# A change to a kernel

A Trainium2 kernel in raw Bass. Each change is traced through the code before it is run; then its result is given, and at the end why.

## The inputs

From the reference program:

~~~python
D_MODEL = 1024
BATCH = 1
SEQ = 256
DEPTH = 2
MEM_LEN = 256
HEAD_DIM = 64
ROPE_THETA = 10000.0
NORM_EPS = 1e-6
BLOCK = 128
SWA_HEADS = 8
SWA_KV_HEADS = 2
SWA_WINDOW = 128
MLA_HEADS = 8
MLA_Q_RANK = 384
MLA_KV_RANK = 256
MLA_NOPE_DIM = 64
MLA_ROPE_DIM = 32
MLA_V_DIM = 64
A_Q = SWA_HEADS * HEAD_DIM
A_KV = SWA_KV_HEADS * HEAD_DIM
EVEN_IN = A_Q + 2 * A_KV + MLA_Q_RANK + MLA_KV_RANK + MLA_ROPE_DIM
EVEN_SPLITS = [A_Q, A_Q + A_KV, A_Q + 2 * A_KV, A_Q + 2 * A_KV + MLA_Q_RANK,
               A_Q + 2 * A_KV + MLA_Q_RANK + MLA_KV_RANK]
EVEN_OUT = SWA_HEADS * HEAD_DIM + MLA_HEADS * MLA_V_DIM
DIL_HEADS = D_MODEL // HEAD_DIM
DIL_PATTERNS = ((128, 1), (512, 4), (2048, 16))
X_HEADS = 4
X_HEAD_DIM = 128
FFN_HIDDEN = -(-8 * D_MODEL // (3 * 256)) * 256
GRID_W = 64
CTX_LEN = 256
EPS = 1e-6
POOL_WINDOWS = (2, 4, 8, 16)
POOL_GROUPS = 4
POOL_GROUP_DIM = D_MODEL // 16
POOL_WIDTH = POOL_GROUPS * POOL_GROUP_DIM
SGU_CHUNK = 128
SGU_HEADS = 4
NA_KH = 8
def setup_inputs(seed=0):
    out = dict(first_inputs(seed))
    for name, value in second_inputs(seed + 1).items():
        if name != "x":
            out[name + "_2"] = value
    return out
def setup_inputs(seed=0):
    import zlib
    import numpy as np
    out = dict(_drawn_inputs(seed))
    spreads = {}
    factors = {'l0_mix_norm': 8.0,
     'l0_sinks': 7.463,
     'l0_q_norm': 8.0,
     'l0_kv_norm': 8.0,
     'l0_x_norm': 8.0,
     'l0_mem_norm': 8.0,
     'l0_ffn_norm': 6.231,
     'l1_mix_norm': 8.0,
     'l1_x_norm': 8.0,
     'l1_mem_norm': 8.0,
     'l1_ffn_norm': 6.571,
     'ctx_2': 21.48,
     'pool_scale_2': 2.708,
     'na_rpb_2': 7.528,
     'c_ctx_2': 8.0}
    for name, (base, spread) in spreads.items():
        noise = np.random.default_rng([zlib.crc32(name.encode()), seed]).standard_normal(out[name].shape)
        drawn = base * np.exp(spread * noise) if base else spread * noise
        out[name] = jnp.asarray(drawn.astype(out[name].dtype))
    for name, factor in factors.items():
        out[name] = (out[name] * factor).astype(out[name].dtype)
    return out
~~~

## The kernel

This version passes the check below. Parts that the changes do not touch are left out, as marked.

~~~python
from contextlib import ExitStack
import numpy as np
import concourse.bass as bass
from concourse import mybir
F32 = mybir.dt.float32
F32R = mybir.dt.float32r
I32 = mybir.dt.int32
ACT = mybir.ActivationFunctionType
ALU = mybir.AluOpType
AX = mybir.AxisListType
P = 128
D = 1024
KD = D // P
S = 256
# ... lines 15 to 20 left out
BANK = 512
SLOT = 2048
RING, PIECE, NFULL = 2 * SLOT, 1024, 8
# ... lines 24 to 47 left out
def constants():
# ... lines 49 to 88 left out
    spread = np.zeros((P, 4, P))
# ... lines 90 to 113 left out
def build(nc, A, out):
    vcol = vec_columns()
    ctx = ExitStack()
    with ctx:
        def sb(name, shape, dt=F32):
            return ctx.enter_context(nc.sbuf_tensor(name, shape, dt))
        def sem(name):
            return ctx.enter_context(nc.semaphore(name))
# ... lines 122 to 124 left out
        RAW = sb("raw", [P, RING])
# ... lines 126 to 131 left out
        ROPE = sb("rope", [P, 4, S])
# ... lines 133 to 135 left out
        VEC = sb("vec", [P, 256])
        MODC = sb("mod", [P, 96, 2])
        MGAIN = sb("mgain", [P, 2, KD, 2])
        SILC = sb("silc", [P, KD, 32])
# ... lines 140 to 144 left out
        PSS = [ctx.enter_context(nc.psum_tensor(f"pss{i}", [P, BANK], F32)) for i in range(2)]
        PST = ctx.enter_context(nc.psum_tensor("pst", [P, BANK], F32))
        PSO = ctx.enter_context(nc.psum_tensor("pso", [P, BANK], F32))
# ... lines 148 to 155 left out
        ident, ones = const("ident"), const("ones")
        def view(t, base, shape, p0=0, p1=P):
            n = 1
            for x in t.shape[1:]:
                n *= x
            dims, step = [], 1
            for k in reversed(shape):
                dims.insert(0, [step, k])
                step *= k
            assert base + step <= n
            return bass.AP(tensor=t[:].tensor, offset=p0 * n + base, ap=[[n, p1 - p0]] + dims)
        TMP = view(PT, 2 * BANK, (2, BANK))
        def wk(base, *shape, **kw):
            return view(WK, base, shape, **kw)
# ... lines 170 to 193 left out
        q_t = lambda tiles, T: wk(0, tiles, T)
        k_t = lambda tiles, T: wk(2048, tiles, T)
        swa_k = wk(1024, 2, S)
        va = wk(1536, NB, P)
        kr = wk(1792, 1, S, p0=64, p1=96)
        kr_turned = wk(3328, 1, S, p0=64, p1=96)
        cq = wk(2048, 3, S)
        ckv = wk(2816, 2, S)
        sq_cq, sq_ckv = wk(3328, 3, S), view(BIAS, 2048, (2, S))
        mv = wk(2048, NB, 512)
        mq = wk(4352, MLA_H, S)
        mk = view(BIAS, 2048, (MLA_H, S))
        v_dil = wk(4096, NB, D)
        v_x = wk(3072, NB, 512)
        v_na = wk(4096, 2 * NB, 512)
        sq1 = wk(4352, KD, S)
        sq_x = view(BIAS, 0, (KD, S))
        sq2 = wk(0, KD, 2 * S)
        sq_ctx, sq_row = wk(0, KD, S), wk(1024, KD, S)
        sq_last = view(SM, 0, (KD, S))
        sq_half = (wk(0, KD, S), sq_last)
        pn = wk(0, 4, S)
        u_t = lambda T: wk(1024, 2, T)
        vs = wk(2048, 4, S)
        pool_a = wk(3072, NB, 4, S)
        po = wk(5120, 2, 2 * S)
        y_t = lambda T: wk(0, KD, T)
# ... lines 221 to 226 stand in the diff
        wpool = view(MASK, 1024, (2, P))
        ot = hr(0, 8, S)
# ... lines 229 to 233 left out
        order = []
        def kp(w):
            return w.rearrange("(k p) n -> p k n", p=P)
        def part(src, base, n, at=0):
            return (base, n, at, src)
        def unit(*parts, words=SLOT, split=True):
            order.append((split, words, parts))
        def full(w, cols=256):
# ... lines 242 to 254 stand in the diff
            n = FFN2 // P * T // 2048
            turns = [("in", 0)]
# ... lines 257 to 259 left out
        w = kp(A["l0_w_in"])
        unit(part(w[:, :, 0:256], 0, 256))
        unit(part(w[:, :, 256:512], 0, 256))
        unit(*[part(w[:, :, 512 + 64 * (i // 2):576 + 64 * (i // 2)], 0, 256, at=64 * i) for i in range(4)])
        unit(part(w[:, :, 640:768], 0, 160), part(w[:, :, 1408:1440], 0, 160, at=128), words=8 * 160)
        unit(part(w[:, :, 768:1024], 0, 256))
        unit(part(w[:, :, 1024:1152], 0, 128), words=8 * 128)
        unit(part(w[:, :, 1152:1408], 0, 256))
        unit(part(kp(A["l0_w_uq"])[:, :, 0:576], 0, 576), words=3 * 576)
        unit(part(kp(A["l0_w_uq"])[:, :, 576:768], 0, 192), words=3 * 192)
        unit(part(kp(A["l0_w_ukv"]), 0, 1024))
        for l in range(2):
            n = f"l{l}_"
            if l:
                full(A["l1_w_qkv"])
            modulation(MODS)
            full(A[n + "w_out"])
            w = kp(A[n + "w_xkv"])
            for c in (0, 256, 512):
                unit(part(w[:, :, c:c + 256], 0, 256))
            full(A[n + "w_xq"])
            unit(part(w[:, :, 768:1024], 0, 256))
            full(A[n + "w_xo"], 512)
            for kind, c in ffn_turns:
                first, tiles = FFN_CHUNKS[c]
                if kind == "in":
                    for m in range(first, first + tiles, 2):
                        for name in ("w_gate", "w_up"):
                            unit(part(kp(A[n + name])[:, :, P * m:P * m + 256], 0, 256))
                else:
                    for m in range(0, D, 256):
                        unit(part(kp(A[n + "w_down"])[:, first:first + tiles, m:m + 256], 0, 256), words=tiles * 256)
        BR = (("w_pool_out_2", 2), ("w_sgu_out_2", 2), ("w_attn_out_2", 4))
        for l in range(2):
            T = 2 * S if l == 0 else S
            w = kp(A["w_in_2"][l])
            for c in (0, 512, 256):
                unit(part(w[:, :, c:c + 256], 0, 256))
            for c in range(768, 2304, 256):
                unit(part(w[:, :, c:c + 256], 0, 256))
            if l == 0:
                modulation(MODS)
            for b, (name, kt) in enumerate(BR):
                for m in range(0, D, P):
                    unit(part(w[:, :, 2304 + b * D + m:2304 + b * D + m + P], 0, P),
                         part(kp(A[name][l])[:, :, m:m + P], 8 * P, P), words=(8 + kt) * P)
            full(A["w_o_2"][l])
            tiles = 2048 // T
            for kind, c in ffn2_turns(T):
                if kind == "in":
# ... lines 310 to 325 stand in the diff
        for i, u in enumerate(order):
            if u[0]:
                if i + 1 in ahead:
                    landing.append(i + 1)
                if nth + NSPLIT < len(split_ids):
                    landing.append(split_ids[nth + NSPLIT])
                nth += 1
            elif i not in ahead:
                landing.append(i)
        def cut(u):
            regions = {}
            for base, n, col, src in order[u][2]:
                regions.setdefault(base, []).append((n, col, src))
            pieces = []
            for base, parts in regions.items():
# ... lines 341 to 343 left out
                for k in range(0, kt, rows):
                    k1 = min(kt, k + rows)
                    pieces.append((base + k * n, (k1 - k) * n, [(n, col, src[:, k:k1, :]) for n, col, src in parts]))
            return pieces
        pieces, raw_at, landed, after, arrivals = {}, {}, {}, {}, []
        total, live, here = [0] * NFULL, [], 0
        for u in landing:
            pieces[u] = cut(u)
            for n, (_, words, parts) in enumerate(pieces[u]):
# ... lines 353 to 425 left out
        w_full = [sem(f"w_full{i}") for i in range(NFULL)]
# ... lines 427 to 431 left out
        cols_free = sem("cols_free")
# ... lines 433 to 456 left out
        o_full = sem("o_full")
        bn_done = sem("bn_done")
# ... lines 459 to 464 stand in the diff
        pad_zero = sem("pad_zero")
        out_sem, out_sem2 = sem("out_sem"), sem("out_sem2")
# ... lines 467 to 469 left out
        fin_root, fin_out, fin_half = sem("fin_root"), sem("fin_out"), sem("fin_half")
        split_free = {}
# ... lines 472 to 477 stand in the diff
            per = BANK // T
# ... lines 479 to 493 left out
        sin64, cos64, sin_mla, cos_mla = (table(lambda i: ROPE[:, i, :], i) for i in range(4))
# ... lines 495 to 514 left out
            turns[KD - 1] = list(range(min(n, KD - 2), KD))
            return turns
# ... lines 517 to 523 stand in the diff
                fence(pe, st)
            def take(kt, n, base=0):
                s = st["split"]
                assert order[st["unit"]][0]
                st["unit"] += 1
                st["split"] += 1
                pe.wait_ge(w_low, split_pieces[s])
                return view(WH, SLOT * (s % NSPLIT), (SLOT,)), view(WL, SLOT * (s % NSPLIT), (SLOT,))
# ... lines 532 to 545 left out
            def product(dst, triples):
                n = len(triples)
                for i, ((lh, ll), (rh, rl)) in enumerate(triples):
                    mm(dst, lh, rh, start=i == 0, stop=False)
                    mm(dst, lh, rl, start=False, stop=False)
# ... lines 551 to 600 left out
            def turned(w, cols, src, kt, T, M=P, ready=None):
                wh, wl = w
                def group(m):
                    return lambda b: [
                        (b[0:M, T * j:T * j + T],
                         [((wh[:, k, cols[i]:cols[i] + M], wl[:, k, cols[i]:cols[i] + M]),
                           (src.high[:, k, 0:T], src.low[:, k, 0:T])) for k in range(kt)])
                        for j, i in enumerate(m)]
                groups_of([group(m) for m in banks(len(cols), T)], ready)
# ... lines 610 to 628 left out
            def modulate(accs, cols):
                u, q = st["unit"], st["freed"]
                assert not order[u][0]
                st["unit"] += 1
                if q % 2 and st["pair"] < q // 2:
                    columns()
                if q % 2 == 0:
                    pair_bank[q // 2], cols_bank[q // 2] = accs[q // 2 % 2], cols
                if q > 1 and q % 2 == 0 and accs[0] is accs[1]:
                    pe.wait_ge(rows_copied, q // 2)
                c, rows = 256 * (q % 2), KD // len(pieces[u])
                for k in range(KD):
                    r, n = 32 * (k % 4), k // rows
                    if k % rows == 0:
                        pe.wait_ge(w_full[landed[u, n][0]], landed[u, n][1])
                    at = raw_at[u, n] + 256 * (k % rows)
                    ins = mm(pair_bank[q // 2][r:r + 32, c:c + 256], SILC[:, k, :], RAW[:, at:at + 256],
                             start=k < 4, stop=k >= 4)
                ins.then_inc(w_free, 1)
                st["freed"] += 1
                for n in range(len(pieces[u])):
                    raw_free[u, n] = (w_free, st["freed"])
            def columns():
                p = st["pair"]
                st["pair"] += 1
                pe.wait_ge(rows_copied, p + 1)
                if p:
                    pe.wait_ge(cols_free, p)
# ... lines 657 to 662 stand in the diff
            def mean_square(sq, nt, T):
                b, w = bank(), T // 4
                for k in range(nt):
                    st["sq"] += 1
                    pe.wait_ge(sq_done, st["sq"])
                    for j in range(4):
                        ins = mm(b[32 * j:32 * j + 32, 0:w], ones[:, 0:32], sq[:, k, w * j:w * j + w],
                                 start=k == 0, stop=k == nt - 1)
                ins.then_inc(acc_full, 1)
            def spread(T, at=0, dst=PST, to=None, column=False):
                w, sel = T // 4, const("spread")
                to = at if to is None else to
                st["spread"] += 1
                pe.wait_ge(root_done, st["spread"])
                for j in range(4):
                    ins = mm(dst[:, to + w * j:to + w * j + w], sel[:, P * j:P * j + P], RSTD[:, at:at + w],
                             start=True, stop=True)
                if column:
                    for j in range(4):
                        lo = w * (j % 2)
                        ins = mm(dst[lo:lo + w, T + j // 2:T + j // 2 + 1], RSTD[:, at:at + w], sel[:, P * j:P * j + 1],
# ... lines 684 to 698 left out
            def attention(tasks, mods=0, lead=None, tail=None, keys=None, ropes=None, late=None):
# ... lines 700 to 747 left out
                part = None
                for j in range(pairs + 2):
                    if 0 < j <= pairs:
                        turn(2 * j - 2)
                    if j + 1 < pairs:
# ... lines 753 to 755 left out
                        if j + 1 == late:
                            pe.wait_ge(rope_done, st["rope"])
# ... lines 758 to 763 left out
                    if j == pairs + 1 and tail is not None:
                        part = tail(stores)
# ... lines 766 to 776 left out
            def heads_product(stores):
                w, b = grid(take(KD, 256), KD, 256), bank()
                def part(lo, hi):
                    for k in range(lo, hi):
                        need(stores + k + 1)
                        for j in range(2):
                            c = slice(P * j, P * j + P)
                            dst, x = b[:, S * j:S * j + S], (ot.high[:, k, :], ot.low[:, k, :])
                            mm(dst, w[0][:, k, c], x[0], start=k == 0 and j == 0, stop=False)
                            mm(dst, w[0][:, k, c], x[1], start=False, stop=False)
                            ins = mm(dst, w[1][:, k, c], x[0], start=False, stop=k == KD - 1 and j == 1)
                    return ins
                def rest():
                    part(3, KD).then_inc(acc_full, 1)
# ... lines 791 to 813 left out
            def last_product(src, step):
                x, far = src.tokens(0, S), src.tokens(S, 2 * S)
                four = [P * j for j in range(4)]
                wa, a = grid(take(4, 512), 4, 512), st["split"] - 1
                turned(wa, four, x, 4, S)
# ... lines 819 to 825 stand in the diff
                for j in range(2):
                    c = slice(P * (2 + j), P * (3 + j))
                    ins = product(acc[:, S * j:S * j + S],
                                  [((wa[0][:, k, c], wa[1][:, k, c]), (far.high[:, k, :], far.low[:, k, :]))
                                   for k in range(4)])
                    if j == 0:
# ... lines 832 to 838 stand in the diff
                st["store"] += KD
                return lambda k: base + k + 1
# ... lines 841 to 859 left out
            spread(S)
            for l in range(2):
# ... lines 862 to 940 left out
                pe.wait_ge(cols_free, st["pair"])
# ... lines 942 to 979 left out
            for l in range(2):
                T = 2 * S if l == 0 else S
                blocks = list(range(T // P))
                if l == 0:
# ... lines 984 to 987 left out
                    wb, bb = grid(take(KD, 256), KD, 256), st["split"] - 1
# ... lines 989 to 1066 left out
                pe.wait_ge(cols_free, st["pair"])
                for src, kt in ((pot(T), 2), (sot(T), 2), (ot_na(T), 4)):
                    for m in range(KD):
                        if m:
                            need(st["store"])
                        if kt == 2 and len(gates) == 1:
                            w = gates[0]
                            gates.append(None)
                        else:
                            w = take(8, P)
                            turned(grid(w, 8, P), [0], at_pair, KD, T)
                        turned(grid(w, kt, P, base=8 * P), [0], src, kt, T)
# ... lines 1079 to 1086 left out
                spread(T)
# ... lines 1088 to 1090 left out
                if l == 0:
                    tables_free.append(st["split"] + 8)
# ... lines 1093 to 1099 stand in the diff
                            if l:
                                side_by_side(1, at_pair, ready=ready)
# ... lines 1102 to 1104 left out
                            step()
                        st["store"] += tiles * T // BANK
                        done[c] = st["store"]
                    else:
                        need(done[c])
                        cols = SLOT // tiles
                        last = l == 1 and (kind, c) == ffn2_turns(T)[-1]
                        if l == 0 and (kind, c) == ffn2_turns(T)[-1]:
                            last_product(hidden(c, T), step)
                            continue
                        for m in range(D // cols):
                            if l:
# ... lines 1117 to 1131 stand in the diff
            st = {"phase": 0, "rot": 0, "task": 0, "acc": 0}
            go = lambda: fence(pool, st)
            nc.gpsimd.memset(EPSC[:], EPS).then_inc(pad_zero, 1)
            nc.gpsimd.memset(SILC[:], 0.0).then_inc(pad_zero, 1)
            def skew():
# ... lines 1137 to 1139 left out
                for l in range(2):
                    pool.dma_start(lines[:, l, 48:79],
                                   A["na_rpb_2"][l].rearrange("h r c -> (h r) c")).then_inc(skew_w, 16)
# ... lines 1143 to 1148 left out
            def rope(raw, cosv, name):
                for g, r in zip(rotated[name], raw):
                    pool.wait_ge(acc_full, g + 1)
                    nc.gpsimd.tensor_tensor(r, r, cosv(r), ALU.mult).then_inc(rot_done, 1)
                    st["rot"] += 1
                    pool.wait_ge(rot_done, st["rot"])
            def attention(tasks, lead=None):
                slots, first = prob_slots(tasks), st["task"]
                for n, t in enumerate(tasks):
# ... lines 1158 to 1161 left out
                    nc.gpsimd.tensor_scalar(p, p, STAT[:, n % len(slots), 6:7], None, ALU.mult).then_inc(p_done, 1)
                st["task"] += len(tasks)
            def bias(l):
# ... lines 1165 to 1174 left out
                for i in range(NB * NA_H):
                    pool.wait_ge(w_low, split_pieces[bias_split[l] + i])
                    row = BIAS[:, i // NA_H, i % NA_H, :]
                    nc.gpsimd.tensor_tensor(row, row, win, ALU.add).then_inc(bias_done, 1)
# ... lines 1179 to 1195 left out
        def _(act):
# ... lines 1197 to 1212 left out
            def split_piece(s, n):
                u = split_ids[s]
                w0, nw, _ = pieces[u][n]
                act.wait_ge(w_full[landed[u, n][0]], landed[u, n][1])
                r = raw_at[u, n]
                nc.scalar.activation(WH[:, s % NSPLIT, w0:w0 + nw], RAW[:, r:r + nw], ACT.Copy).then_inc(w_high, 1)
# ... lines 1219 to 1261 left out
            def gained_highs(units, gain, n=4):
                nc.scalar.activation(SCRATCH[:, st["roots"] % 11:st["roots"] % 11 + 1], EPSC[:], ACT.Sqrt)
                st["roots"] += 1
                for u in range(units):
                    if u < units - 1:
                        split()
                    for i in range(n * u // units, n * (u + 1) // units):
# ... lines 1269 to 1271 left out
                        for k in tiles:
                            st["store"] += 1
                            nc.scalar.activation(at_pair.high[:, k, 0:S], XC[:, k, 0:S], ACT.Copy,
                                                 scale=VEC[:, gain + k:gain + k + 1]).then_inc(high_done, 1)
# ... lines 1276 to 1363 left out
            def modulation_rows(upto):
                while st["pair"] < upto:
                    p = st["pair"]
                    st["pair"] += 1
                    act.wait_ge(w_free, 2 * p + 2)
                    nc.scalar.activation(RSTD[:], pair_bank[p][:], ACT.Copy).then_inc(rows_copied, 1)
# ... lines 1370 to 1378 left out
            nc.scalar.activation(VEC[:, 128:244], b[:, 128:244], ACT.Copy).then_inc(free, 1)
# ... lines 1380 to 1385 left out
            for l in range(2):
                if l == 0:
# ... lines 1388 to 1395 left out
                    nc.scalar.activation(ROOTED, VEC[:, f:f + KD], ACT.Square).then_inc(gain_done, 1)
# ... lines 1397 to 1418 left out
                    nc.scalar.activation(ROPE[:], ROPE[:], ACT.Sin).then_inc(sin_done, 1)
# ... lines 1420 to 1534 left out
            for l in range(2):
# ... lines 1536 to 1603 left out
                residual_squares(4, sq2 if T == 2 * S else sq1, T)
                root(KD, T)
# ... lines 1606 to 1618 stand in the diff
                                    nc.scalar.activation(SM[:, st["sig"] % 2, S * j:S * j + S], b[:, S:2 * S],
                                                         ACT.Copy).then_inc(relu_done, 1)
                                st["sig"] += 1
                                highs([hidden(c, T).tiles(m, m + 2)])
                            for n in banks(2, T) if l == 0 else ():
# ... lines 1624 to 1628 left out
                                st["sig"] += 1
                                highs([hidden(c, T).tiles(m + n[0], m + n[-1] + 1)],
# ... lines 1631 to 1639 stand in the diff
                            st["roots"] += 1
                            for u in range(4):
# ... lines 1642 to 1648 left out
                            nc.scalar.activation(RCOL, RCOL, ACT.Sqrt, scale=1.0 / D, bias=EPSC[:]).then_inc(fin_root, 1)
# ... lines 1650 to 1655 left out
                        elif (kind, c) == ffn2_turns(T)[-1]:
                            nc.scalar.activation(SCRATCH[:, st["roots"] % 11:st["roots"] % 11 + 1], EPSC[:], ACT.Sqrt)
# ... lines 1658 to 1664 stand in the diff
                            st["acc"] = g + 1
                            root(KD, S)
# ... lines 1667 to 1675 left out
                            half_squares(1, g + 3, 4)
                            half_squares(1, g + 4, 6)
# ... lines 1678 to 1691 stand in the diff
            BIG = 3.0e38
            def link(ins):
# ... lines 1694 to 1703 left out
            def split_piece(s, n):
                u = split_ids[s]
                w0, nw, _ = pieces[u][n]
                done = split_pieces[s] - len(pieces[u]) + n + 1
                dve.wait_ge(w_high, done)
                r, c = raw_at[u, n], slice(w0, w0 + nw)
                V.tensor_tensor(WL[:, s % NSPLIT, c], RAW[:, r:r + nw], WH[:, s % NSPLIT, c].bitcast(F32),
                                ALU.subtract).then_inc(w_low, 1)
                raw_free[u, n] = (w_low, done)
# ... lines 1713 to 1750 left out
            def spreaded():
                st["spread"] += 1
                dve.wait_ge(spread_done, st["spread"])
# ... lines 1754 to 1759 left out
            def norm_tiles(src, dsts, T, gain, at=0, halfway=None, lead=None):
                k = 0
                for n, d in enumerate(dsts):
# ... lines 1763 to 1769 left out
                    for j in range(d.high.shape[1]):
                        ins = V.scalar_tensor_tensor(t[:, j, :], src[:, k, 0:T], VEC[:, gain + k:gain + k + 1],
                                                     PST[:, at:at + T], ALU.mult, ALU.mult)
                        k += 1
                    ins.then_inc(val_done, 1)
                    pending.append((i, d, None))
                flush()
            def gain_tiles(src, dsts, T, gain, at=0):
                k = 0
                for d in dsts:
                    i = room()
                    t = tmp_like(i, d.high)
                    for j in range(d.high.shape[1]):
                        ins = V.scalar_tensor_tensor(t[:, j, :], src[:, k, 0:T], VEC[:, gain + k:gain + k + 1],
                                                     PST[:, at:at + T], ALU.mult, ALU.mult)
                        k += 1
                    ins.then_inc(val_done, 1)
                    pending.append((i, d, None))
            def plain_norm(src, dst, gain=None, at=0):
                rstd(S, at)
                for k in range(KD):
                    if gain is None:
                        ins = V.tensor_tensor(dst[:, k, :], src[:, k, 0:S], PST[:, at:at + S], ALU.mult)
                    else:
                        ins = V.scalar_tensor_tensor(dst[:, k, :], src[:, k, 0:S], VEC[:, gain + k:gain + k + 1],
                                                     PST[:, at:at + S], ALU.mult, ALU.mult)
                link(ins)
# ... lines 1797 to 1803 stand in the diff
                for d in dsts:
                    i = room()
                    t = tmp_like(i, d.high)
                    parts = [(k + j, j, s) for j in range(d.high.shape[1]) for s in range(T // S)]
                    for kk, j, s in parts:
                        c, x = slice(S * s, S * s + S), slice(S * (s + s0), S * (s + s0) + S)
                        ins = V.scalar_tensor_tensor(t[:, j, c], XC[:, kk, x], MGAIN[:, which, kk, s + s0:s + s0 + 1],
                                                     PST[:, x], ALU.mult, ALU.mult)
                    ins.then_inc(val_done, 1)
                    pending.append((i, d, [(j, slice(S * s, S * s + S),
                                            MODC[:, 48 * l + 24 * which + kk, s + s0:s + s0 + 1]) for kk, j, s in parts]))
# ... lines 1815 to 1817 left out
            def mod_norm(l, which, T):
                rstd(T)
                mod_tiles(l, which, norm_chunks(T), T)
            def gained_low(m, gain):
                for k in m:
                    st["store"] += 1
                    dve.wait_ge(high_done, st["store"])
                    V.scalar_tensor_tensor(at_pair.low[:, k, 0:S], XC[:, k, 0:S], VEC[:, gain + k:gain + k + 1],
                                           at_pair.high[:, k, 0:S].bitcast(F32), ALU.mult, ALU.subtract)\
# ... lines 1827 to 1832 left out
            def times_row(dst, g, scale=1.0):
                dve.wait_ge(acc_full, g + 1)
                V.scalar_tensor_tensor(dst, PSACC[g % 4][:].rearrange("p (a n) -> p a n", a=2), scale, RROW2, ALU.mult,
                                       ALU.mult).then_inc(acc_free[g % 4], 1)
            def memory(l, lo=0, hi=4):
                gain = vcol[f"l{l}_mem_norm"]
                for n, d in list(enumerate(mem_chunks()))[lo:hi]:
                    i = room()
                    t = tmp_like(i, d.high)
                    for j in range(2):
                        k = 2 * n + j
                        ins = V.tensor_scalar(t[:, j, :], memn[:, k, :], VEC[:, gain + k:gain + k + 1], None, ALU.mult)
                    ins.then_inc(val_done, 1)
                    pending.append((i, d, None))
# ... lines 1847 to 1853 left out
            def modulation(upto):
                while st["mod"] < upto:
                    p = st["mod"]
                    st["mod"] += 1
                    dve.wait_ge(cols_full, p + 1)
                    bm = vcol["b_mod_2"] + 4 * p
                    bias = VEC[:, bm:bm + 4]
                    new = MODC[:, 4 * p:4 * p + 4, :]
                    parts = cols_bank[p][:].rearrange("p (c g r) -> p c r g", c=4, r=32)[:, :, 0:2, :]
                    V.tensor_reduce(new, parts, AX.X, ALU.add).then_inc(cols_free, 1)
# ... lines 1864 to 1869 stand in the diff
                dve.wait_ge(rope_done, st["turned"])
            def key_turned():
                b, free = bank()
                V.tensor_tensor(kr_turned[:, 0, :], b[64:96, 0:S], sin_mla(kr)[:, 0, :], ALU.mult).then_inc(free, 1)
                st["rot"] += 1
                own(free)
            def key_spread():
                rep = lambda a: bass.AP(tensor=a.tensor, offset=a.offset, ap=[list(a.ap[0]), [0, MLA_H], [1, S]])
                dve.wait_ge(rot_done, st["rot"])
                turned(V.tensor_tensor(mk[64:96, :, :], rep(kr), rep(kr_turned[:, 0, :]), ALU.add))
            def rope(raw, sinv):
                dve.wait_ge(stored, st["store"])
                for i, r in enumerate(raw):
# ... lines 1883 to 1887 left out
                    V.tensor_tensor(tmp, rot, sinv(r), ALU.mult).then_inc(free, 1)
# ... lines 1889 to 1891 left out
                    turned(V.tensor_tensor(r, r, tmp, ALU.add))
            def final_tiles(u):
# ... lines 1894 to 1896 left out
                for t in (1, 0):
# ... lines 1898 to 1900 left out
                    V.tensor_tensor(out_nat[:, t, c], OUT_T[t][u // 2][:, S * (u % 2):S * (u % 2) + S], out_gain[:, c],
                                    ALU.mult).then_inc(fin_y, 1)
# ... lines 1903 to 1938 left out
            def attention(tasks, mods=0, lead=None, both=False, between=()):
# ... lines 1940 to 1965 left out
                def inverse(n):
# ... lines 1967 to 1974 left out
                    if both:
                        p = slots[n % len(slots)][:, 0:S]
                        V.tensor_scalar(p, p, stat[:, 6:7], None, ALU.mult).then_inc(p_done, 1)
                    p, c = slots[n % len(slots)][:, S:2 * S], 5 + t["nq"]
                    V.tensor_scalar(p, p, stat[:, c:c + 1], None, ALU.mult).then_inc(p_done_dve, 1)
# ... lines 1980 to 2015 left out
            def angle(i):
# ... lines 2017 to 2031 left out
                if i == 3:
                    V.tensor_copy(STAT[:, 0, 0:1], ROPE[:, 0, 0:1]).then_inc(angles, 1)
            for k in range(KD):
                g = st["acc"] + k // 2
                dve.wait_ge(acc_free[g % 4], g // 4 + 1)
                V.tensor_tensor(sq_x[:, k, :], XC[:, k, 0:S], XC[:, k, 0:S], ALU.mult).then_inc(sq_done, 1)
            st["acc"] += 5
            for l in range(2):
# ... lines 2040 to 2122 left out
                for kind, c in ffn_turns:
                    tiles = FFN_CHUNKS[c][1]
                    if kind == "in":
                        for m in range(0, tiles, 2):
# ... lines 2127 to 2141 left out
                            V.tensor_tensor(TMP[:, i % 2, :].rearrange("p (a n) -> p a n", a=2), gate,
                                            b[:].rearrange("p (a n) -> p a n", a=2), ALU.mult).then_inc(free, 1)
# ... lines 2144 to 2173 left out
            for l in range(2):
# ... lines 2175 to 2193 left out
                for b in range(nb):
                    V.tensor_scalar(vs[:, b, :], vs[:, b, :], BN[:, b, 6:7], BN[:, b, 8:9], ALU.subtract,
                                    ALU.mult).then_inc(ln_done, 1)
# ... lines 2197 to 2210 left out
                for s in range(T // S):
# ... lines 2212 to 2215 left out
                    V.tensor_scalar(t[:, 1, :], b[:, S:2 * S], VEC[:, ps + 1:ps + 2], None, ALU.mult).then_inc(free, 1)
# ... lines 2217 to 2220 left out
                for s in range(T // S):
# ... lines 2222 to 2224 left out
                    V.tensor_tensor(TMP[:, i % 2, :].rearrange("p (a n) -> p a n", a=2),
                                    b[:, 0:BANK].rearrange("p (a n) -> p a n", a=2),
                                    u_t(T)[:, :, c], ALU.mult).then_inc(free, 1)
# ... lines 2228 to 2241 left out
                for b3 in range(3):
                    for m in range(KD):
# ... lines 2244 to 2255 left out
                        V.tensor_tensor(tmp if b3 else y, SM[:, i % 2, 0:T], b[:, 0:T], ALU.mult).then_inc(free, 1)
                        if b3:
                            own(free)
                            ins = V.tensor_tensor(y, y, tmp, ALU.add)
# ... lines 2260 to 2274 left out
                    if i < 3:
                        split()
# ... lines 2277 to 2292 stand in the diff
                                st["sig"] += 1
                                for j in range(2):
                                    b, free = bank()
                                    st["relu"] += 1
                                    dve.wait_ge(relu_done, st["relu"])
                                    half = s[:, S * j:S * j + S]
                                    V.tensor_tensor(half, half, b[:, 0:S], ALU.add).then_inc(free, 1)
                                    own(free)
                                V.scalar_tensor_tensor(TMP[:, i % 2, :], s, 0.0, s, ALU.max, ALU.mult)\
                                    .then_inc(val_done, 1)
                                pending.append((i, hidden(c, T).tiles(m, m + 2), None))
                                flush()
                            for n in banks(2, T) if l == 0 else ():
                                b, free = bank()
                                st["relu"] += 1
                                dve.wait_ge(relu_done, st["relu"])
                                i = room()
                                V.tensor_tensor(TMP[:, i % 2, :], SM[:, st["sig"] % 2, :], b[:], ALU.mult)\
                                    .then_inc(free, 1)
                                st["sig"] += 1
# ... lines 2313 to 2318 stand in the diff
                        nu = D * tiles // SLOT
                        nbk = 8 * T // BANK
                        last = l == 1 and (kind, c) == ffn2_turns(T)[-1]
                        if l == 0 and (kind, c) == ffn2_turns(T)[-1]:
                            singles = single_chunks()
# ... lines 2324 to 2331 stand in the diff
                            mod_tiles(1, 0, singles[0:2], S, hold=True)
                            residual_half(2, 48 * l + 40, 1)
                            mod_tiles(1, 0, singles[2:3], S, k=2, hold=True)
                            split()
# ... lines 2336 to 2341 stand in the diff
                            for m in banks(8, T)[i * nbk // nu:(i + 1) * nbk // nu]:
                                if l:
                                    residual_sums(m, 48 * l + 40)
                                else:
# ... lines 2346 to 2357 stand in the diff
            V.reciprocal(RCOL, RCOL).then_inc(fin_root, 1)
            dve.wait_ge(fin_root, 3)
            for j in range(2):
# ... lines 2361 to 2363 left out
                V.tensor_scalar(y, y, RCOL[:, 0:1], None, ALU.mult).then_inc(fin_half, 1)
            assert st["split"] == len(split_ids)
        @block.sync
        def _(sp):
            def rows(name):
                return A[name][0].rearrange("(b p) d -> p b d", p=P)
            def small_tables(l):
                sp.wait_ge(w_low, split_pieces[tables_free[l]])
                sp.wait_ge(pad_zero, 4 + l)
                sp.dma_start(raw_sgu, A["sgu_w_2"][l].rearrange("h p q -> p h q")).then_inc(sgu_in, 16)
                for g in range(4):
                    lo = 64 * (g % 2)
                    sp.dma_start(wpool[lo:lo + 64, g // 2, lo:lo + 64], A["w_pool_2"][l, g]).then_inc(b2_in, 16)
                sp.dma_start(sgu_b, A["sgu_b_2"][l:l + 1].rearrange("o h p -> o (h p)")).then_inc(b2_in, 16)
                sp.dma_start(pool_a, A["pool_m"].rearrange("p (b g t) -> p b g t", b=NB, g=4)).then_inc(b2_in, 16)
            sp.dma_start(nat[0], rows("x")).then_inc(x_in, 16)
            for at, i in enumerate(landing):
# ... lines 2381 to 2383 left out
                if at == NSPLIT:
                    sp.dma_start(nat[1], rows("mem")).then_inc(mem_in, 16)
                    sp.dma_start(nat[2], rows("ctx_2")).then_inc(ctx_in, 16)
                    sp.dma_start(MASK[:], A["masks"]).then_inc(masks_in, 16)
# ... lines 2388 to 2429 left out
~~~

## The check

Each version is built for the chip and then run in the instruction-level simulator with its race detector on. The run must end, and the outputs must be finite and agree with the reference within bounds. A version can fail by a data race, a semaphore race, a deadlock, NaN or inf, wrong values, a read of memory that it has not written, or a refusal by the build. The simulator fills memory that was never written with NaN and refuses most reads of bytes that still belong to an earlier tile.

## Change 1, to the kernel above

~~~diff
--- before.py
+++ after.py
@@ -221,6 +221,8 @@
         out_nat, out_gain = wk(0, NB, D), wk(2048, D)
         OUT_T = ((PSS[0], PSO), (PSS[1], PST))
         lines = wk(0, 2, 127, p1=120)
+        def mod_sum(q, s):
+            return wk(D * q, D) if s else (view(ROPE, 0, (D,)) if q % 2 == 0 else wk(2 * D, D))
         sgu_b = PT[0:1, 0, 0, :]
         sgu_t = view(MASK, 0, (4, P))
         raw_sgu = view(MASK, 512, (4, P))
@@ -242,13 +244,21 @@
             kt = w.shape[0] // P
             for c in range(0, w.shape[1], cols):
                 unit(part(kp(w)[:, :, c:c + cols], 0, cols), words=kt * cols)
-        mod_units = [(l, c) for l in range(2) for c in range(0, 6 * D, 256)]
+        mod_units = [(0, c) for c in range(0, 6 * D, 256)]
         mod_used, ahead = [], []
         def modulation(n):
             for l, c in mod_units[len(mod_used):len(mod_used) + n]:
                 unit(part(kp(A["w_mod_2"][l])[:, :, c:c + 256], 0, 256), split=False)
                 mod_used.append(1)
         MODS = 8
+        late_mods = []
+        def late_modulation():
+            q, j = (len(late_mods) // 8, len(late_mods) % 8) if len(late_mods) < 16 else \
+                (2 + (len(late_mods) - 16) // 4, 2 * ((len(late_mods) - 16) % 4))
+            n = 1 if q < 2 else 2
+            unit(part(kp(A["w_mod_2"][1])[:, j:j + n, D * q:D * q + D], 0, D), words=n * D, split=False)
+            late_mods.append((q, j, n))
+            ahead.append(len(order) - 1)
         FFN_CHUNKS = [(0, 8), (8, 8), (16, 6)]
         ffn_turns = [("in", 0), ("in", 1), ("out", 0), ("in", 2), ("out", 1), ("out", 2)]
         def ffn2_turns(T):
@@ -310,16 +320,14 @@
                     for m in range(P * tiles * c, P * tiles * (c + 1), 256):
                         unit(part(kp(A["w_ff1_2"][l])[:, :, m:m + 256], 0, 256))
                         if l == 0:
-                            modulation(1)
-                            ahead.append(len(order) - 1)
+                            late_modulation()
                 else:
                     cols = SLOT // tiles
                     for m in range(0, D, cols):
                         unit(part(kp(A["w_ff2_2"][l])[:, tiles * c:tiles * (c + 1), m:m + cols], 0, cols))
-                        if l == 0 and m == 0:
-                            modulation(1)
-                            ahead.append(len(order) - 1)
-        assert len(mod_used) == len(mod_units)
+                        if l == 0:
+                            late_modulation()
+        assert len(mod_used) == len(mod_units) and late_mods[-1] == (5, 6, 2)
         split_ids = [i for i, u in enumerate(order) if u[0]]
         landing = split_ids[0:NSPLIT]
         nth = 0
@@ -459,6 +467,7 @@
         ln_root = sem("ln_root")
         ln_done = sem("ln_done")
         skew_w = sem("skew_w")
+        mod_added, mod_summed, mod_known = sem("mod_added"), sem("mod_summed"), sem("mod_known")
         bias_in = sem("bias_in")
         sgu_in = sem("sgu_in")
         b2_in = sem("b2_in")
@@ -472,6 +481,8 @@
         rotated = {}
         ffn_split, bias_split, tables_free = [], [], []
         raw_free = {}
+        mod_ready = [16, 32, 40, 48, 56, 64]
+        mod_end = [sum(q <= p for q, j, n in late_mods) for p in range(6)]
         pair_bank, cols_bank = {}, {}
         block = ctx.enter_context(nc.Block())
         def banks(m, T):
@@ -517,7 +528,7 @@
         @block.tensor
         def _(pe):
             st = {"phase": 0, "acc": 0, "unit": 0, "split": 0, "task": 0, "sq": 0, "freed": 0, "store": 0,
-                  "pair": 0, "rope": 0, "spread": 0}
+                  "pair": 0, "rope": 0, "spread": 0, "late": 0, "steps": 0}
             mm = nc.tensor.matmul
             waited = [0]
             def go():
@@ -657,6 +668,18 @@
                 for c in range(4):
                     ins = nc.tensor.transpose(cols_bank[p][:, P * c:P * c + P], RSTD[:, P * c:P * c + P], ident)
                 ins.then_inc(cols_full, 1)
+            def late_columns(steps):
+                while st["late"] < sum(end <= steps - 2 for end in mod_end):
+                    q = st["late"]
+                    if q:
+                        pe.wait_ge(mod_known, q)
+                    pe.wait_ge(mod_added, mod_ready[q])
+                    for s in range(2 if q < 2 else 1):
+                        for c in range(KD):
+                            ins = mm(PSO[:, KD * s + c:KD * s + c + 1], mod_sum(q, s)[:, P * c:P * c + P], ones[:, 0:1],
+                                     start=True, stop=True)
+                    ins.then_inc(mod_summed, 1)
+                    st["late"] += 1
             def all_columns():
                 while st["pair"] < st["freed"] // 2:
                     columns()
@@ -819,7 +842,7 @@
                 step()
                 wb, b = grid(take(4, 512), 4, 512), st["split"] - 1
                 turned(wb, four, x, 4, S)
-                all_columns()
+                step()
                 turned(wa, four[0:2], far, 4, S)
                 mean_square(sq_half[0], KD, S)
                 acc = bank()
@@ -832,7 +855,9 @@
                         spread(S)
                 ins.then_inc(acc_full, 1)
                 split_free[a] = (acc_full, st["acc"])
-                turned(wb, four, far, 4, S)
+                turned(wb, four[0:2], far, 4, S)
+                late_columns(len(late_mods) + 2)
+                turned(wb, four[2:4], far, 4, S)
                 split_free[b] = (acc_full, st["acc"])
             def one_by_one():
                 base = st["store"]
@@ -1093,7 +1118,10 @@
                 pe.wait_ge(max_done, st["task"])
                 def step():
                     if l == 0:
-                        modulate((PSO, PSS[0]), PSS[1])
+                        assert not order[st["unit"]][0]
+                        st["unit"] += 1
+                        st["steps"] += 1
+                        late_columns(st["steps"])
                 for kind, c in ffn2_turns(T):
                     if kind == "in":
                         for m in range(tiles // 2):
@@ -1117,15 +1145,11 @@
                                 side_by_side(1, hidden(c, T), kt=tiles)
                             else:
                                 project(1, hidden(c, T), T, m=cols // P, kt=tiles)
-                            if m == 0:
-                                step()
+                            step()
                             if last and m:
                                 turn_out(m - 1, st["acc"] - 3)
                         if last:
                             turn_out(3, st["acc"] - 1)
-                if l == 0:
-                    all_columns()
-                    pe.wait_ge(cols_free, st["pair"])
             assert st["unit"] == len(order)
         @block.gpsimd
         def _(pool):
@@ -1606,13 +1630,9 @@
                 split()
                 shifted_highs(l, 1, T)
                 tiles = 2048 // T
-                steps = 2 * st["pair"]
                 for kind, c in ffn2_turns(T):
                     if kind == "in":
                         for m in range(0, tiles, 2):
-                            if l == 0:
-                                modulation_rows((steps - 1) // 2)
-                                steps += 1
                             if l:
                                 for j in range(2):
                                     b, free = bank()
@@ -1631,9 +1651,6 @@
                                       ready=(acc_free[g % 4], g // 4 + 1))
                             split()
                     else:
-                        if l == 0:
-                            modulation_rows((steps - 1) // 2)
-                            steps += 1
                         if l and (kind, c) == ffn2_turns(T)[-1]:
                             split(2)
                             nc.scalar.activation(SCRATCH[:, st["roots"] % 11:st["roots"] % 11 + 1], EPSC[:], ACT.Sqrt)
@@ -1658,7 +1675,6 @@
                             st["roots"] += 1
                             half_squares(0, st["acc"], 0)
                             half_squares(0, st["acc"] + 1, 2)
-                            modulation_rows(len(mod_units) // 2)
                             half_squares(0, st["acc"] + 2, 4)
                             half_squares(0, st["acc"] + 3, 6)
                             g = st["acc"] + 4
@@ -1678,14 +1694,12 @@
                         else:
                             st["acc"] += 8
                             split(D * tiles // SLOT)
-                if l == 0:
-                    modulation_rows(len(mod_units) // 2)
             act.wait_ge(out_sem, 32)
             assert st["split"] == len(split_ids)
         @block.vector
         def _(dve):
             st = {"phase": 0, "chain": 0, "acc": 0, "task": 0, "rot": 0, "sig": 0, "split": 0, "store": 0, "mod": 0,
-                  "relu": 0, "turned": 0, "spread": 0}
+                  "relu": 0, "turned": 0, "spread": 0, "late": 0, "added": 0, "known": 0}
             go = lambda: fence(dve, st)
             V = nc.vector
             pending = []
@@ -1797,7 +1811,7 @@
             def mod_gain(l, which):
                 gcol = vcol[f"norm{which + 1}_g_2"] + 8 * l
                 m = 48 * l + 24 * which + 8
-                for s in range(2):
+                for s in range(1 if l and which else 2):
                     link(V.scalar_tensor_tensor(MGAIN[:, which, :, s], MODC[:, m:m + 8, s], 1.0,
                                                 VEC[:, gcol:gcol + 8], ALU.add, ALU.mult))
             def mod_tiles(l, which, dsts, T, s0=0, k=0, hold=False):
@@ -1864,6 +1878,35 @@
                     dve.wait_ge(cols_free, p + 1)
                     V.tensor_tensor(new, new, bass.AP(tensor=bias.tensor, offset=bias.offset,
                                                       ap=[list(bias.ap[0]), list(bias.ap[1]), [0, 2]]), ALU.add)
+            def late_modulation():
+                q, j, n = late_mods[st["late"]]
+                u = ahead[st["late"]]
+                late_known(sum(end <= st["late"] - 4 for end in mod_end))
+                st["late"] += 1
+                for i in range(len(pieces[u])):
+                    dve.wait_ge(w_full[landed[u, i][0]], landed[u, i][1])
+                    w = RAW[:, raw_at[u, i]:raw_at[u, i] + D]
+                    for s in range(2 if q < 2 else 1):
+                        acc, part = mod_sum(q, s), SILC[:, j + i, s:s + 1]
+                        if j + i == 0:
+                            ins = V.tensor_scalar(acc, w, part, None, ALU.mult)
+                        else:
+                            dve.wait_ge(mod_added, st["added"] - (q < 2))
+                            ins = V.scalar_tensor_tensor(acc, w, part, acc, ALU.mult, ALU.add)
+                        st["added"] += 1
+                        ins.then_inc(mod_added, 1)
+                    raw_free[u, i] = (mod_added, st["added"])
+            def late_known(upto):
+                while st["known"] < upto:
+                    q = st["known"]
+                    st["known"] += 1
+                    dve.wait_ge(mod_summed, q + 1)
+                    bm = vcol["b_mod_2"] + 48 + KD * q
+                    for s in range(2 if q < 2 else 1):
+                        ins = V.tensor_tensor(MODC[:, 48 + KD * q:48 + KD * q + KD, s], PSO[:, KD * s:KD * s + KD],
+                                              VEC[:, bm:bm + KD], ALU.add)
+                    ins.then_inc(mod_known, 1)
+                    dve.wait_ge(mod_known, q + 1)
             def turned(ins):
                 st["turned"] += 1
                 ins.then_inc(rope_done, 1)
@@ -2277,16 +2320,9 @@
                 mod_norm(l, 1, T)
                 split()
                 tiles = 2048 // T
-                steps = 2 * st["mod"]
                 for kind, c in ffn2_turns(T):
-                    if l == 0 and kind == "out":
-                        modulation((steps - 2) // 2)
-                        steps += 1
                     if kind == "in":
                         for m in range(0, tiles, 2):
-                            if l == 0:
-                                modulation((steps - 2) // 2)
-                                steps += 1
                             if l:
                                 i = room()
                                 s = SM[:, st["sig"] % 2, :]
@@ -2313,6 +2349,8 @@
                                 pending.append((i, hidden(c, T).tiles(m + n[0], m + n[-1] + 1), None))
                                 flush()
                             split()
+                            if l == 0:
+                                late_modulation()
                     else:
                         if l == 0 and (kind, c) == ffn2_turns(T)[-1]:
                             mod_gain(1, 0)
@@ -2324,8 +2362,9 @@
                             for i in range(4):
                                 residual_half(2 * i, 48 * l + 40, 0)
                                 if i == 1:
-                                    modulation(len(mod_units) // 2 - 1)
-                            modulation(len(mod_units) // 2)
+                                    late_modulation()
+                            late_modulation()
+                            late_known(5)
                             residual_half(0, 48 * l + 40, 1)
                             inverted(S)
                             spreaded()
@@ -2336,6 +2375,7 @@
                             mod_tiles(1, 0, singles[3:8], S, k=3)
                             split()
                             residual_half(4, 48 * l + 40, 1)
+                            late_known(6)
                             residual_half(6, 48 * l + 40, 1)
                             continue
                         for i in range(nu):
@@ -2346,12 +2386,12 @@
                                     residual_bank(m, 48 * l + 40, T)
                             if i < nu - 1 or (kind, c) != ffn2_turns(T)[-1]:
                                 split()
+                            if l == 0:
+                                late_modulation()
                             if last and i:
                                 final_tiles(i - 1)
                         if last:
                             final_tiles(3)
-                if l == 0:
-                    modulation(len(mod_units) // 2)
             dve.wait_ge(fin_sq, 8)
             V.tensor_reduce(RCOL, STAT[:, 0:2, 0:4], AX.X, ALU.add).then_inc(fin_root, 1)
             dve.wait_ge(fin_root, 2)
~~~

### Trace

1. Diff in order.
 - `mod_sum` gives views: s=1 at WK[1024q..]; s=0 in ROPE for even q, WK[2048:3072] for odd q.
 - `mod_units` drops to layer 0; `late_modulation` queues layer 1 as row blocks of 1024 columns, after every l=0 FFN2 unit.
 - New semaphores `mod_added`, `mod_summed`, `mod_known`; tables `mod_ready`, `mod_end`.
 - PE gets `late_columns`, writing PSO; `step` skips a unit and calls it. `last_product` splits the wb far product. The final `all_columns` and `cols_free` wait go.
 - ACT loses `modulation_rows` in the FFN.
 - DVE gets `late_modulation` and `late_known`; `mod_gain(1,1)` writes s=0 only.

2. Unit counts. Old FFN2 modulation took the remaining 24 of 48 units, with T=512, tiles=4: two per "in" chunk and one per "out" chunk, so 8 chunks. New: two per "in" and two per "out" (cols=512, D/512=2), so 32. The generator needs 8+8 for q=0,1 and 4×4 for q=2..5, which is 32; the last is (5,6,2), as asserted. The 24 layer-0 units equal three `modulation(MODS)` calls.

3. PE's unit order. Each "in" trip calls `step()`, each "out" trip now calls it unconditionally, and `last_product` calls it after wa and after wb. That follows split, late, split, late; the assertion in `step` checks it. Total steps: 32. DVE calls once per "in" pair, once per "out" i (nu=2), and twice in the last branch: 32 too.

4. Values. `mod_end` is [8,16,20,24,28,32]. `mod_added` rises by 2 per j for q<2, giving 16 and 32, then by 8 per q: 40, 48, 56, 64. `mod_ready` agrees.

5. Layout. Source row 128k+p pairs with `SILC[:, j + i, s:s + 1]`. `late_columns` contracts partitions against ones, so PSO column c, partition p is output 128c+p, landing in MODC 48+8q+c. The old bias for pair 12 was b_mod+4·12 = +48, the same start. Ones must be unit valued; its definition is left out.

6. Pieces. A two-row unit has 2048 words. PIECE is 1024, so two pieces of one 1024-word row are expected, and `RAW[:, raw_at[u, i]:...+D]` reads one row per piece. The lines that fix `rows` are left out; the old 256-column unit split by `KD // len(pieces[u])` is consistent with PIECE // n.

7. Is DVE's in-place accumulation ordered against itself? The Trainium skill's Vector page says the DRAIN after every DVE op does not make a same-engine read-after-write safe. For q<2, before s=0 of j=1, added=2 and the wait is for 1, the s=0 write; before s=1, added=3 and the wait is for 2, the s=1 write. For q≥2 the wait is for the full count. `dve.wait_ge(mod_added, st["added"] - (q < 2))` closes it. Operands are SBUF fp32 from partition 0, with a [P,1] scalar, which is legal.

8. Can an accumulator be overwritten while PE still reads it? q=2 reuses ROPE at late=16; at late=12, `late_known` had q0 (8≤8) and waited mod_summed 1. q=3 starts at 20, where 16≤16 forces q1 first. q=4 at 24 forces q2; q=5 at 28 forces q3. The call stands before the writes.

9. PSO. PE waits `mod_known, q` before writing q, so DVE's read of q−1 is over and no bank is shared at once. Each column uses start=True and nothing accumulates, so cleared has_written bits do no harm. Readers left from attention were guarded before the old PSO use; the new first write comes later, at step 10. Afterwards `late_known(6)` precedes DVE's last residuals, which layer 1's PE work depends on, covering the removed cols_free wait.

10. Deadlock? PE step 10 waits for 8 units; DVE supplies unit 8 after evacuating product 8, already issued. Step 18 wants mod_known 1, given at late=12. Step 22 wants 2, given at the 21st call (late=20) after evacuating product 21. Steps 26 and 30 want 3 and 4, given at late=24 and 28. In the last branch late=30 and 31 ask only for 4; then `late_known(5)` needs mod_summed 5 from step 30. PE's `late_columns(34)` needs mod_known 5 and mod_added 64, both supplied before DVE waits on anything later. `late_known(6)` waits for PE work standing after wb[0:2], whose bank residual_half(4) reads first. No cycle appears.

11. Ring. Landing puts late unit k before split k+NSPLIT. DVE runs `split()` and then the late unit: at most 2048+2048 words in 4096, which fits. In the last branch late 30 and 31 precede the splits: 30 frees its room for 31 while the split stays resident. DVE could stall only if its splits ran one unit further ahead; the lines before the FFN that would show the phase are left out. `raw_free[u, i] = (mod_added, st["added"])` is set after both s reads.

12. Memory lifetimes. WK[0:3072] held y and sq2, with T=512. PE's sq2 reads end before the spread that `mod_norm` waits on, so DVE's later writes are ordered. `pool_a` arrives at WK[3072:], just above. `sq_half[0]` takes WK[0:2048] late, when q0 and q1 are summed; PE did those reads before the accumulators that ACT waits for. ROPE has exactly 1024 words, and its other visible readers are all in the first program. SILC's ACT write reaches DVE through PE's cols_full.

13. The s=1 columns of layer 1, q≥2, are never written. Layer 1 runs at T=S, so `T // S` is 1 and the second norm, gates and shifts use s=0; q0 and q1 fill both for the context keys. `mod_gain(1, 0)` needs q1, known since late=20.

14. Removed pieces. The RSTD row copies and the PSS use vanish together on PE, ACT and DVE. Layer 0's 12 pairs were already complete when the old code set `steps = 2 * st["mod"]`; its first call asked only for pair 11, consistent with nothing pending. Splitting `turned(wb, four, ...)` into two twos gives the same two banks at T=256.

15. Weighing: no fault follows from the printed lines. The riskiest access is DVE's overwrite of ROPE and WK[2048:3072] for q≥2, closed by `late_known(sum(end <= st["late"] - 4 ...))`. Remaining doubt lies in the unseen ring phase and unseen WK users. A pass is forecast.

Verdict before the run: it passes the check (chance of passing: 80 in 100).

### Result

The version passed the check. It also gave the right result on a Trainium2 chip.

## Why change 1 passed

A near version read memory that it had not written, or went out of bounds:

~~~text
RuntimeError: Attempt to read data for sbuf tensor mod (id: 21) accessed memory that's uninitialized
~~~

From that version to this one:

~~~diff
--- before.py
+++ after.py
@@ -1812,5 +1812,5 @@
                 gcol = vcol[f"norm{which + 1}_g_2"] + 8 * l
                 m = 48 * l + 24 * which + 8
-                for s in range(2):
+                for s in range(1 if l and which else 2):
                     link(V.scalar_tensor_tensor(MGAIN[:, which, :, s], MODC[:, m:m + 8, s], 1.0,
                                                 VEC[:, gcol:gcol + 8], ALU.add, ALU.mult))
~~~

The new scheme no longer fills all of layer 1's MODC. `late_known` writes `for s in range(2 if q < 2 else 1)`, and `late_columns` and `late_modulation` use the same count, so for q = 2 to 5 only s = 0 is produced. The place most easily missed is an older reader of both columns.

`mod_gain(1, 1)` is that reader. Its `m = 48 * l + 24 * which + 8` is 80, which is 48 + 8·4, so it reads the block of q = 4. With `for s in range(2)` it would read `MODC[:, m:m + 8, s]` at s = 1, which the printed code leaves unwritten. `for s in range(1 if l and which else 2)` stops at s = 0. `mod_gain(1, 0)` has m = 56, the block of q = 1, where both columns are written, so it may keep two.

The near version differs in that loop line only. Its message names `sbuf tensor mod`, which is MODC, as uninitialized; the message does not name the instruction, but the one line that differs removes only this read of MODC (with its write to MGAIN), and the version without it passed, so this is the read reported. The rule comes from the check: memory that was never written may as a rule not be read. In the kernel before the change, both s columns were written by the pairwise `modulation`, so the wider loop was safe there.

The trace in hindsight. Step 13 decided it: "The s=1 columns of layer 1, q≥2, are never written", with q0 and q1 filling both. Step 1 had recorded that `mod_gain(1,1)` writes s=0 only, but step 13 did not tie that line to block 80 to 87, and step 15 named the ROPE and WK reuse as riskiest.

Recounted: 32 late units, `mod_end` [8,16,20,24,28,32], and `mod_added` 16, 32, 40, 48, 56, 64. The piece shape in step 6, the ring phase in step 11, other WK users in step 12 and layer 1's other readers in step 13 rested partly on left-out lines. The pass settles them for the simulator, and the chip gave the right result too.

To carry over. When a change stops producing part of a table, work out for each older reader the block and column it indexes and check that the new producer still writes them; here `mod_gain(1, 1)` had to shrink with `late_known`.
